# A change to a kernel

A Trainium2 kernel in raw Bass. Each change is traced through the code before it is run; then its result is given, and at the end why.

## The inputs

From the reference program:

~~~python
D_MODEL = 1024
BATCH = 1
SEQ = 1024
DEPTH = 2
N_META = 16
BLK = 128
PAD_LEAD = BLK - N_META
D_MIX = 2 * D_MODEL
N_MIXERS = 4
D_GROUP = D_MIX // N_MIXERS
HEAD_DIM = 64
N_HG = D_GROUP // HEAD_DIM
FOX_HEADS = N_HG
MLA_HEADS = N_HG
MLA_NOPE = HEAD_DIM
MLA_ROPE = 32
MLA_V = HEAD_DIM
MLA_Q_RANK = D_MODEL // 4
MLA_KV_RANK = D_MODEL // 8
DSA_HEADS = N_HG
DSA_KV = 2
IDX_HEADS = 8
IDX_DIM = 64
TOPK_MAX = 256
SWA_HEADS = N_HG
SWA_KV = 2
WINDOW = 128
REL_BUCKETS = 32
REL_MAX_DIST = 128
ROPE_BASE = 10000.0
LN_EPS = 1e-5
RMS_EPS = 1e-6
NEG = -1e30
ALPHA = (2 * DEPTH) ** 0.25
BETA = (8 * DEPTH) ** -0.25
VALUE_COLS = ('a_v', 'c_v', 'd_v')
D_IN = sum(s for _, s in IN_COLS)
kernel_name = 'hymba_fox_mla_dsa_swa_deepnorm'
_drawn_inputs = setup_inputs
def setup_inputs(seed: int = 0) -> dict:
    key = jax.random.key(seed)
    ks = jax.random.split(key, 16)
    f32 = jnp.float32
    col_scale = jnp.asarray(np.concatenate(
        [np.full((s,), BETA if name in VALUE_COLS else 1.0, dtype=np.float32) for name, s in IN_COLS]))
    ukv_scale = jnp.concatenate([jnp.ones((MLA_HEADS, MLA_NOPE), f32),
                                 jnp.full((MLA_HEADS, MLA_V), BETA, f32)], axis=-1).reshape(-1)
    return {
        'x': jax.random.normal(ks[0], (BATCH, SEQ, D_MODEL), f32),
        'meta_tokens': jax.random.normal(ks[1], (N_META, D_MODEL), f32),
        'ln0_g': 1.0 + 0.02 * jax.random.normal(ks[2], (D_MODEL,), f32),
        'ln0_b': 0.02 * jax.random.normal(ks[3], (D_MODEL,), f32),
        'rel_bias': 0.5 * jax.random.normal(ks[4], (REL_BUCKETS, DSA_HEADS + SWA_HEADS), f32),
        'w_in': jax.random.normal(ks[5], (DEPTH, D_MODEL, D_IN), f32) * D_MODEL ** -0.5 * col_scale,
        'b_f': 1.0 + 0.1 * jax.random.normal(ks[6], (DEPTH, FOX_HEADS), f32),
        'mla_gq': 1.0 + 0.02 * jax.random.normal(ks[7], (DEPTH, MLA_Q_RANK), f32),
        'mla_gkv': 1.0 + 0.02 * jax.random.normal(ks[8], (DEPTH, MLA_KV_RANK), f32),
        'w_uq': jax.random.normal(ks[9], (DEPTH, MLA_Q_RANK, MLA_HEADS * (MLA_NOPE + MLA_ROPE)), f32) * MLA_Q_RANK ** -0.5,
        'w_ukv': jax.random.normal(ks[10], (DEPTH, MLA_KV_RANK, MLA_HEADS * (MLA_NOPE + MLA_V)), f32) * MLA_KV_RANK ** -0.5 * ukv_scale,
        'sinks': 0.5 * jax.random.normal(ks[11], (DEPTH, SWA_HEADS), f32),
        'w_out': jax.random.normal(ks[12], (DEPTH, D_MIX, D_MODEL), f32) * D_MIX ** -0.5 * BETA,
        'ln_g': 1.0 + 0.02 * jax.random.normal(ks[13], (DEPTH, D_MODEL), f32),
        'ln_b': 0.02 * jax.random.normal(ks[14], (DEPTH, D_MODEL), f32),
    }
def setup_inputs(seed=0):
    import zlib
    import numpy as np
    out = dict(_drawn_inputs(seed))
    spreads = {}
    factors = {'meta_tokens': 8.0,
     'ln0_g': 2.778,
     'ln0_b': 2.973,
     'rel_bias': 8.0,
     'b_f': 8.0,
     'mla_gq': 8.0,
     'mla_gkv': 8.0,
     'w_uq': 6.925,
     'w_ukv': 4.798,
     'sinks': 8.0}
    for name, (base, spread) in spreads.items():
        noise = np.random.default_rng([zlib.crc32(name.encode()), seed]).standard_normal(out[name].shape)
        drawn = base * np.exp(spread * noise) if base else spread * noise
        out[name] = __import__('jax').numpy.asarray(drawn.astype(out[name].dtype))
    for name, factor in factors.items():
        out[name] = (out[name] * factor).astype(out[name].dtype)
    return out
~~~

## The kernel

This version passes the check below. Parts that the changes do not touch are left out, as marked.

~~~python
from contextlib import ExitStack
# ... lines 2 to 7 stand in the diff
AX = mybir.AxisListType
D_MODEL, SEQ, DEPTH = 1024, 1024, 2
N_META, BLK = 16, 128
PAD = BLK - N_META
NB = SEQ // BLK + 1
NPAD = NB * BLK
NTOK = NPAD - PAD
KT = D_MODEL // BLK
HD, NH = 64, 8
# ... lines 17 to 24 left out
B_SCALE = (HD + ROPE) ** -0.5
# ... lines 26 to 30 left out
LINE = 384
# ... lines 32 to 40 left out
    bank = {8: 0, 7: 0, 6: 2, 5: 0, 4: 1 if br != "I" else 2, 3: 0, 2: 2 if br != "I" else 1, 1: 0, 0: 2}[i]
# ... lines 42 to 46 left out
def pair_slots(br, a):
    if a == 0:
        return [(0, 0)]
    if br == "D":
        return [(2 * a - 2, 9), (2 * a - 1, 7), (2 * a, 8)]
    return [(k, k) for k in range(2 * a)] + [(2 * a, 8)]
# ... lines 53 to 59 stand in the diff
        self.ring = 0
        self.parts = {}
        self.xt_end = {}
        for b in range(NB):
            self.layer_norm(-1, b)
# ... lines 65 to 69 left out
    def add(self, kind, **kw):
        kw["kind"] = kind
        kw["upto"] = dict(self.n)
        self.items.append(kw)
        return kw
    def take(self, key, k=1):
        v = self.n[key]
        self.n[key] += k
        return v
# ... lines 79 to 88 left out
    def pj_groups(self, count, by="act", bank=None):
        out = []
        for _ in range(count):
            g, k = self.take("pj"), self.take("pj_" + by)
            c = bank
            if bank is None:
                c = self.ring
                self.ring = (self.ring + 1) % 4
            out.append((g, c, self.banks([c], ("pj_" + by, k + 1)), k + 1))
        return out
    def mt(self, l, what, **kw):
        self.part(l, self.take("wt"), what, [0, 1, 2], **kw)
    def part(self, l, wt, what, chunks, bank=None, **kw):
# ... lines 102 to 110 stand in the diff
            self.add("ct", l=l, b=NB - 1, cn=NB * l + NB - 1, tg=self.take("tg"))
    def ms(self, l, what):
        self.add("ms", l=l, what=what, ms=self.take("ms"))
    def layer_norm(self, l, b):
        ln = self.take("ln")
        self.add("ln", l=l, b=b, ln=ln, xprev=self.xt_end.get(ln - 2))
    def x_transpose(self, l, b):
        ln = (l + 1) * NB + b
        tg = self.take("tg", 2)
        self.xt_end[ln] = tg + 2
        self.add("xt", l=l, b=b, ln=ln, tg=tg)
    def layer(self, l):
        self.ms(l, "start")
        self.tm(l, "TC")
        cum = self.take("cum")
        rows = [self.row(("cum_stored", 32 * (cum + 1))) for _ in range(2)]
        self.add("cum", l=l, cum=cum, rows=rows, waits=self.banks([0, 1, 2], ("cum_free", cum + 1)))
        self.mt(l, "IK")
        for p in range(4):
            self.mt(l, "IQ", p=p)
            for e in range(2):
                for i in range(2, NB):
                    ix = self.take("ix")
                    k0, n, nb, w, bank = score_shape("I", i)
                    waits = self.banks(range(bank, bank + nb), ("relu_done", ix + 1))
                    row, rwaits = self.row(("acc_done", ix + 1))
                    self.add("ix", l=l, p=p, e=e, i=i, ix=ix, n=n, nb=nb, w=w, bank=bank, waits=waits,
                             row=row, rwaits=rwaits, first=(p == 0 and e == 0), last=(p == 3 and e == 1))
        self.tm(l, "TA")
        self.ms(l, "A")
        self.pending, self.pv_next, self.rec_next = [], None, None
        for h in range(2):
# ... lines 143 to 152 stand in the diff
                self.mt(l, "Q", br="D", p=h // 2)
            self.head(l, "D", h)
        self.flush()
        self.tm(l, "TB")
        self.add("uw", l=l)
# ... lines 158 to 168 stand in the diff
                self.mt(l, "Q", br="C", p=h // 2)
            self.head(l, "C", h)
        self.flush()
        self.add("wo", l=l)
        first = 0 if l < DEPTH - 1 else 1
        for b in range(first, NB):
            yy = self.take("yy")
            bank = 2 * (yy % 2)
            self.add("y", l=l, b=b, yy=yy, bank=bank, waits=self.banks([bank, bank + 1], ("y_free", yy + 1)),
                     first=(b == first))
            self.layer_norm(l, b)
            if l < DEPTH - 1 and b > first:
                self.x_transpose(l, b - 1)
        if l < DEPTH - 1:
# ... lines 183 to 197 stand in the diff
            self.rec_next = None
    def flush(self):
# ... lines 200 to 206 stand in the diff
            hu = self.hunit
            self.hunit += 1
        gwt = self.take("wt") if h % 2 == 0 else None
        nwt = self.take("wt") if br == "A" and h + 1 < NH else None
        for i in ORDER:
            step = self.take("step")
            k0, n, nb, w, bank = score_shape(br, i)
            waits = self.banks(range(bank, bank + nb), ("exp_done", step + 1))
            slots = key_slots(br, i)
            ntg = -(-len(slots) // 4)
            tg = self.take("tg", ntg)
            row, rwaits = self.row(("t_full", tg + ntg))
            a = (i + 1) // 2
            og = self.n["og"]
            if i % 2 or i == 0:
                self.take("og")
            s = dict(l=l, br=br, h=h, i=i, step=step, k0=k0, n=n, nb=nb, w=w, bank=bank, waits=waits,
                     slots=slots, tg=tg, ntg=ntg, row=row, rwaits=rwaits, a=a, og=og, hu=hu, ds=self.take("ds") if br == "D" else None)
# ... lines 225 to 244 left out
def build(nc, t_in, out):
# ... lines 246 to 249 left out
    lines = nc.dram_tensor("lines", (2 * NH, LINE), F32, kind="Internal")
    cumd = [nc.dram_tensor(f"cumd{l}", (2, NH, NPAD), F32, kind="Internal").ap() for l in range(DEPTH)]
    ctx = ExitStack()
    with ctx:
        def sb(name, shape, dt=F32):
# ... lines 255 to 269 stand in the diff
        mix_in = qk[:, 0:4096].rearrange("p (r k t) -> p r k t", r=2, k=16)
        vw = sb("vw", [BLK, KT * 512])
        u_q = vw[:, 0:2048].rearrange("p (k c) -> p k c", k=2)
        u_k = vw[:, 2048:2560]
        u_v = vw[:, 2560:3072]
# ... lines 275 to 281 left out
        score = sb("score", [BLK, so])
        res_in = score[:, 0:2048].rearrange("p (r n) -> p r n", r=2)
        x_new = score[:, 2048:4096].rearrange("p (r n) -> p r n", r=2)
        xT = sb("xT", [BLK, KT, NPAD])
        cT = sb("cT", [BLK, 3, NPAD])
# ... lines 287 to 292 stand in the diff
        ident = sb("ident", [BLK, BLK])
        anti = sb("anti", [BLK, BLK])
        ident_b = sb("ident_b", [BLK, BLK], BF16)
        tri_b = sb("tri_b", [BLK, BLK], BF16)
        upper1 = sb("upper1", [BLK, 4 * BLK])
# ... lines 298 to 304 left out
        gq = small[:, 2:2 + 2 * DEPTH]
        gkv = small[:, 6:6 + DEPTH]
# ... lines 307 to 324 left out
        ps_s = ctx.enter_context(nc.psum_tensor("ps_s", [BLK, 4, 512], F32))
        ps_t = ctx.enter_context(nc.psum_tensor("ps_t", [BLK, 2, 512], F32))
        ps_o = ctx.enter_context(nc.psum_tensor("ps_o", [BLK, 2, 512], F32))
        rtmp = sb("rtmp", [BLK, 348])
        names = """pj_full pj_act pj_dve s_full relu_full relu_done acc_done max_done exp_done es_done
# ... lines 330 to 336 stand in the diff
        mx_st = [sem(f"mx_st{i}") for i in range(4)]
        mb_ld = [sem(f"mb_ld{i}") for i in range(2)]
        r_ld = [sem(f"r_ld{i}") for i in range(2)]
        x_st = [sem(f"x_st{i}") for i in range(2)]
        row_ld = [sem(f"row_ld{i}") for i in range(2)]
        vw_ld = sem("vw_ld")
# ... lines 343 to 346 left out
        w_used, vw_used, head_end, head_of, a_end = {}, {}, {}, {}, {}
        for it in items:
# ... lines 349 to 361 left out
        c_end = {it["l"]: it["step"] + 1 for it in items if it["kind"] == "qk" and it["br"] == "C"}
        gate_ready, at = {}, 0
        for it in items:
            if it["kind"] == "mt" and it["what"] == "G":
# ... lines 366 to 372 stand in the diff
        def tok0(b):
            return 0 if b == 0 else N_META + BLK * (b - 1)
        def col0(b):
            return PAD if b == 0 else BLK * b
# ... lines 377 to 384 left out
        def _(sp):
            for dst, src in ((ident, "ident"), (anti, "anti"), (upper1, "upper1"), (rel, "rel_bias"),
                             (rope_t, "rope_t"), (bf, "b_f")):
                sp.dma_start(dst[:], t_in[src]).then_inc(S["consts"], 16)
# ... lines 389 to 417 left out
            for it in items:
                kind, l = it["kind"], it["l"]
                if kind == "ln":
                    ln, b = it["ln"], it["b"]
                    M = ln_rows(b)
                    if l < 0:
                        if ln >= 2:
                            sp.wait_ge(S["ln_done"], ln - 1)
                        src = t_in["meta_tokens"] if b == 0 else x_dram[0, BLK * (b - 1):BLK * b, :]
                        sp.dma_start(res_in[0:M, ln % 2, :], src).then_inc(r_ld[ln % 2], 16)
                    done = [(ln - 1, b - 1)] if b > (1 if l == DEPTH - 1 else 0) else []
                    if b == NB - 1:
                        done.append((ln, b))
                    for n, c in done:
                        sp.wait_ge(S["ln_done"], n + 1)
                        M = ln_rows(c)
                        dst = resid[l + 1][tok0(c):tok0(c) + M, :] if l < DEPTH - 1 else out[0, BLK * (c - 1):BLK * c, :]
                        sp.dma_start(dst, x_new[0:M, n % 2, :]).then_inc(x_st[n % 2], 16)
                if kind == "ms" and it["what"] == "start":
                    sp.wait_ge(S["ln_done"], it["upto"]["ln"])
                    sp.wait_ge(S["y_free"], it["upto"]["yy"]) if l > 0 else None
                    sp.dma_start(vw[:, 0:KT * 272], t_in["w_tc"][l]).then_inc(vw_ld, 16)
                    if l > 0:
                        sp.wait_ge(S["y_full"], it["upto"]["yy"])
                    for j in range(2):
                        wt = it["upto"]["wt"] + j
                        sp.dma_start(w_ring[:, wt % 2], t_in["w_feat"][l, j]).then_inc(w_ld[wt % 2], 16)
                if kind == "cum":
                    sp.wait_ge(S["pj_full"], vw_used[(l, "TC")])
                    sp.dma_start(vw[:, 0:KT * 512], t_in["w_ta"][l]).then_inc(vw_ld, 16)
                    sp.wait_ge(S["cum_free"], it["cum"] + 1)
                    for j in range(2):
                        sp.dma_start(cumd[l][j], probs[0:NH, it["rows"][j][0], :]).then_inc(S["cum_stored"], 16)
# ... lines 451 to 462 stand in the diff
                        sp.wait_ge(S["s_full"], a_end[(l, h - 2)])
                    sp.dma_start(q_t[h % 2][HD + 1:HD + 2, :], cumd[l][0, h:h + 1, PAD:]).then_inc(row_ld[h % 2], 16)
                    sp.dma_start(k_t[h % 2][HD:HD + 1, :], cumd[l][1, h:h + 1, PAD:]).then_inc(row_ld[h % 2], 16)
                if kind == "mt" and it["last"] and (it["wt"] % MT_PER_LAYER) < MT_PER_LAYER - 2:
                    load_w(it["wt"] + 2)
                if kind == "uw":
                    sp.wait_ge(S["pj_full"], vw_used[(l, "TB")])
# ... lines 470 to 476 stand in the diff
                    tile = "ABCD".index(it["br"]) * 4 + it["h"] // 2
                    sp.wait_ge(S["o_free"], og + 1)
                    sp.dma_start(mixed[l][tile, r0:r0 + HD, c0:c0 + w], mixg[r0:r0 + HD, og % 4, 0:w]
                                 ).then_inc(mx_st[og % 4], 16)
                if kind == "qk" and it["hu"] is not None and it["i"] == NB - 1 and it["hu"] >= 1:
                    load_hankel(it["hu"] + 1)
                if kind == "wo":
                    sp.wait_ge(S["pv_done"], it["upto"]["pv"])
# ... lines 485 to 488 left out
                    for j in range(4):
                        sp.wait_ge(mx_st[j], 16 * len([g for g in range(it["upto"]["og"]) if g % 4 == j]))
                    for j in range(2):
                        sp.wait_ge(x_st[j], 16 * len([n for n in range(it["upto"]["ln"]) if n % 2 == j]))
                if kind == "y":
                    yy, b, ln = it["yy"], it["b"], it["upto"]["ln"]
                    M = ln_rows(b)
# ... lines 496 to 504 left out
        def _(pe):
# ... lines 506 to 510 left out
            for it in items:
                kind, l = it["kind"], it["l"]
                if kind == "xt":
                    M = ln_rows(it["b"])
                    pe.wait_ge(S["ln_done"], it["ln"] + 1)
                    for j in range(2):
                        tg = it["tg"] + j
                        if tg >= 2:
                            pe.wait_ge(S["t_free"], tg - 1)
                        for c in range(4):
                            k = 4 * j + c
                            mm = pe.transpose(ps_t[:, tg % 2, c * BLK:c * BLK + M],
                                              x_new[0:M, it["ln"] % 2, k * BLK:(k + 1) * BLK], ident[0:M, 0:M])
                        mm.then_inc(S["t_full"], 1)
                elif kind == "tm":
                    b, what = it["b"], it["what"]
                    g, bank, free, _ = it["groups"][0]
                    if b == 0:
                        pe.wait_ge(vw_ld, vw_need(l, what))
# ... lines 530 to 540 stand in the diff
                    mm.then_inc(S["pj_full"], 1)
                elif kind == "ct":
                    tg = it["tg"]
                    pe.wait_ge(S["cn_done"], it["cn"] + 1)
                    pe.wait_ge(S["t_free"], tg - 1)
                    for j in range(3):
                        mm = pe.transpose(ps_t[:, tg % 2, j * BLK:(j + 1) * BLK],
                                          cn[:, it["cn"] % 2, j * BLK:(j + 1) * BLK], ident[:])
                    mm.then_inc(S["t_full"], 1)
                elif kind == "cum":
                    pe.wait_ge(S["cum_in"], it["cum"] + 1)
                    waits(pe, it["waits"])
                    for c in range(3):
                        for b in range(3 * c + 3):
                            j = max(b - 3 * c, 0)
                            src = upper1[:, 0:(3 - j) * BLK] if b >= 3 * c else upper1[:, BLK:4 * BLK]
                            mm = pe.matmul(ps_s[0:NH, c, j * BLK:3 * BLK], f3[5][:, b, :], src,
                                           start=(b == 0), stop=True, skip_group_check=(b > 0))
                    mm.then_inc(S["cum_full"], 1)
                elif kind == "mt":
                    wt = it["wt"]
                    pe.wait_ge(w_ld[wt % 2], 16 * (wt // 2 + 1))
                    for (g, bank, free, _), (c0, w) in zip(it["groups"], it["chunks"]):
                        waits(pe, free)
                        for k in range(KT):
                            mm = pe.matmul(ps_s[:, bank, 0:w], w_ring[:, wt % 2, k, :],
                                           xT[:, k, PAD + c0:PAD + c0 + w], start=(k == 0), stop=(k == KT - 1))
                        mm.then_inc(S["pj_full"], 1)
                elif kind == "qb":
                    for (g, bank, free, _), (c0, w) in zip(it["groups"], CHUNKS):
                        waits(pe, free)
                        for k in range(2):
                            mm = pe.matmul(ps_s[:, bank, 0:w], u_q[:, k, it["h"] * BLK:(it["h"] + 1) * BLK],
# ... lines 574 to 591 left out
                elif kind == "qk":
# ... lines 593 to 606 left out
                    for c in range(nb):
# ... lines 608 to 619 left out
                        mm = pe.matmul(dst, qh, kh[:, it["k0"] + c * w:it["k0"] + (c + 1) * w],
                                       start=True, stop=True)
                        for j, (d2, lhs, rhs) in enumerate(extra):
                            mm = pe.matmul(d2, lhs, rhs, start=False, stop=True, skip_group_check=True)
                    mm.then_inc(S["s_full"], 1)
                elif kind == "tp":
                    M = ln_rows(it["i"])
                    pe.wait_ge(S["nrm_done"], it["step"] + 1)
                    for j in range(it["ntg"]):
                        tg = it["tg"] + j
                        pe.wait_ge(S["t_free"], tg - 1)
                        for c, (kb, _) in enumerate(it["slots"][4 * j:4 * j + 4]):
                            mm = pe.transpose(ps_t[:, tg % 2, c * BLK:c * BLK + M],
                                              probs[0:M, it["row"], kb * BLK:(kb + 1) * BLK], ident[0:M, 0:M])
                        mm.then_inc(S["t_full"], 1)
                elif kind == "pv":
# ... lines 636 to 653 stand in the diff
                    M = ln_rows(it["b"])
                    pe.wait_ge(mb_ld[yy % 2], 16 * (yy // 2 + 1))
                    waits(pe, it["waits"])
                    for half in range(2):
                        for k in range(16):
                            if it["first"] and half == 0 and k % 4 == 0:
                                pe.wait_ge(wo_ld[k // 4], 16 * (l + 1))
                            mm = pe.matmul(ps_s[0:M, bank + half, :], mix_in[:, yy % 2, k, 0:M],
                                           w_out[:, k, half * 512:(half + 1) * 512],
                                           start=(k == 0), stop=(k == 15))
                    mm.then_inc(S["y_full"], 1)
        @block.scalar
        def _(act):
            chain = [0]
            def link(ins):
                chain[0] += 1
                ins.then_inc(S["act_chain"], 1)
                act.wait_ge(S["act_chain"], chain[0])
# ... lines 672 to 687 stand in the diff
                    if what == "TC":
# ... lines 689 to 695 stand in the diff
                            act.wait_ge(S["t_full"], ct_end[c - 2])
                        if b == 0:
                            act.wait_ge(S["line_stored"], 32)
                        nc.scalar.activation(cn[:, c % 2, :], ps_s[:, bank, 0:384], ACT.Copy)
                        link(nc.scalar.activation(squares[:, 0:Q_RANK], ps_s[:, bank, 0:Q_RANK], ACT.Square,
                                                  accum_out=cstat[:, c % 2, 0:1]))
# ... lines 702 to 715 stand in the diff
                    act.wait_ge(S["cum_full"], it["cum"] + 1)
                    for j, (row, rw) in enumerate(it["rows"]):
                        waits(act, rw)
                        a = nc.scalar.activation(probs[0:NH, row, :].rearrange("p (c t) -> p c t", c=3),
                                                 ps_s[0:NH, 0:3, 0:3 * BLK], ACT.Copy, scale=(1.0, -1.0)[j])
                    a.then_inc(S["cum_free"], 1)
                elif kind == "mt":
                    what = it["what"]
                    for (g, bank, _, nth), (c0, w) in zip(it["groups"], it["chunks"]):
                        act.wait_ge(S["pj_full"], g + 1)
                        ps = ps_s[:, bank, 0:w]
                        cs = slice(c0, c0 + w)
                        done = S["pj_act"]
                        if what == "IK":
                            act.wait_ge(S["ms_done"], it["upto"]["ms"])
# ... lines 731 to 742 left out
                        elif what == "G":
# ... lines 744 to 746 left out
                            done = S["gate_in"]
# ... lines 748 to 756 left out
                elif kind == "qb":
                    for (g, bank, _, nth), (c0, w) in zip(it["groups"], CHUNKS):
                        act.wait_ge(S["pj_full"], g + 1)
                        nc.scalar.activation(q_t[it["h"] % 2][0:HD, c0:c0 + w], ps_s[0:HD, bank, 0:w], ACT.Copy,
                                             scale=B_SCALE).then_inc(S["half_done"], 1)
# ... lines 762 to 767 left out
                elif kind == "qk":
                    br, i, step = it["br"], it["i"], it["step"]
                    M = ln_rows(i)
                    act.wait_ge(S["max_done"], step + 1)
                    waits(act, it["rwaits"])
                    if br == "D":
                        s0 = NH * l + it["h"]
                        nc.scalar.activation(esink[0:M, step % 4:step % 4 + 1], sink[0:M, s0:s0 + 1], ACT.Exp,
                                             bias=nmax[0:M, step % 4:step % 4 + 1]).then_inc(S["es_done"], 1)
                    off = p_off(br, i)
                    dst = probs[0:M, it["row"], off:off + it["n"]].rearrange("p (c t) -> p c t", c=it["nb"])
                    nc.scalar.activation(dst, ps_s[0:M, it["bank"]:it["bank"] + it["nb"], 0:it["w"]], ACT.Exp,
                                         bias=nmax[0:M, step % 4:step % 4 + 1],
                                         accum_out=psums[0:M, step % 4:step % 4 + 1]).then_inc(S["exp_done"], 1)
                elif kind == "tp":
# ... lines 783 to 798 stand in the diff
            def link(ins):
                chain[0] += 1
                ins.then_inc(S["dve_chain"], 1)
                dve.wait_ge(S["dve_chain"], chain[0])
# ... lines 803 to 806 left out
            dve.tensor_scalar(nsink, sink, -1.0, None, ALU.mult).then_inc(S["small_done"], 1)
            dve.wait_ge(S["line_full"], 1)
            dve.tensor_tensor(line_sb, ps_o[0:NH, :, 0:LINE], lmask, ALU.add).then_inc(S["line_ready"], 1)
# ... lines 810 to 833 left out
            for it in items:
# ... lines 835 to 905 left out
                elif kind == "mt":
                    what = it["what"]
# ... lines 908 to 913 left out
                    if what == "KR":
                        for (g, bank, _, nth), (c0, w) in zip(it["groups"], CHUNKS):
                            dve.wait_ge(S["pj_full"], g + 1)
# ... lines 917 to 920 left out
                            dve.tensor_copy(k_t[1][64:96, cs], k_t[0][64:96, cs]).then_inc(S["pj_dve"], 1)
                    top_ops(l, 2 * len(it["chunks"]))
                elif kind == "qb":
                    for (g, bank, _, nth), (c0, w) in zip(it["groups"], CHUNKS):
                        hcount[0] += 1
                        dve.wait_ge(S["half_done"], hcount[0])
                        q = q_t[it["h"] % 2][64:96, c0:c0 + w]
                        dve.scalar_tensor_tensor(rtmp[64:96, 0:w], ps_s[96:128, bank, 0:w], B_SCALE,
                                                 rope_t[96:128, c0:c0 + w], ALU.mult, ALU.mult)
                        link(dve.scalar_tensor_tensor(q, ps_s[64:96, bank, 0:w], B_SCALE,
# ... lines 931 to 942 stand in the diff
                    if br == "C" and it["h"] == 0 and it["i"] == NB - 1:
                        top_ops(l, TOP_OPS)
                    dve.wait_ge(S["s_full"], step + 1)
                    nm = nmax[0:M, step % 4:step % 4 + 1]
                    m = dve.tensor_reduce(nm, ps_s[0:M, it["bank"]:it["bank"] + it["nb"], 0:it["w"]], AX.XY,
                                          ALU.max, negate=True)
# ... lines 949 to 955 left out
                elif kind == "rec":
                    step = it["step"]
                    M = ln_rows(it["i"])
                    c = slice(step % 4, step % 4 + 1)
                    dve.wait_ge(S["exp_done"], step + 1)
                    if it["br"] == "D":
                        dve.wait_ge(S["es_done"], it["ds"] + 1)
                        link(dve.tensor_tensor(psums[0:M, c], psums[0:M, c], esink[0:M, c], ALU.add))
                    link(dve.reciprocal(rinv[0:M, c], psums[0:M, c]))
                    off = p_off(it["br"], it["i"])
# ... lines 966 to 981 stand in the diff
            def link(ins):
                chain[0] += 1
                ins.then_inc(S["pool_chain"], 1)
                pool.wait_ge(S["pool_chain"], chain[0])
            nc.gpsimd.memset(xT[:, :, 0:PAD], 0.0).then_inc(S["zero_done"], 1)
            pool.wait_ge(S["consts"], 16 * 9)
            pool.wait_ge(S["zero_done"], 1)
            for it in items:
                kind, l = it["kind"], it["l"]
                if kind == "ln":
                    M, r = ln_rows(it["b"]), it["ln"] % 2
                    pool.wait_ge(S["ln_var"], it["ln"] + 1)
                    link(nc.gpsimd.tensor_scalar(rstd[0:M, r, 1:2], mv[0:M, r, 1:2], LN_EPS, None, ALU.add))
# ... lines 995 to 1000 stand in the diff
                    if it["cn"] >= 2:
                        pool.wait_ge(S["cn_done"], it["cn"] - 1)
                    link(nc.gpsimd.tensor_scalar(crs[:, r, 0:1], cstat[:, r, 0:1], 1.0 / Q_RANK, RMS_EPS,
                                                 ALU.mult, ALU.add))
# ... lines 1005 to 1008 left out
                    pool.wait_ge(S["cn_rs"], it["cn"] + 1)
                elif kind == "ms":
                    what = it["what"]
                    if what == "start":
                        if l > 0:
                            pool.wait_ge(S["y_full"], it["upto"]["yy"])
                        link(nc.gpsimd.memset(k_t[0][HD:BLK, :], 0.0))
                        nc.gpsimd.memset(k_t[1][0:HD, :], 0.0).then_inc(S["ms_done"], 1)
                    elif what == "A":
# ... lines 1018 to 1025 stand in the diff
                        for t in (q_t[0], q_t[1], k_t[0], k_t[1]):
                            link(nc.gpsimd.memset(t[HD:HD + 2, :], 1.0))
                        nc.gpsimd.memset(small[:, 200:201], 0.0).then_inc(S["ms_done"], 1)
                    else:
                        pool.wait_ge(S["s_full"], it["upto"]["step"])
# ... lines 1031 to 1033 left out
                    pool.wait_ge(S["ms_done"], it["ms"] + 1)
def p_off(br, i):
    return BLK * (i - 1) if br == "D" and i >= 2 else PAD
def runs(slots):
    out = []
    for c, s in enumerate(slots):
        if out and out[-1][1] + out[-1][2] == s:
            out[-1] = (out[-1][0], out[-1][1], out[-1][2] + 1)
        else:
            out.append((c, s, 1))
    return out
def feature_tiles():
    off, at = {}, 0
# ... lines 1047 to 1055 left out
    for it in Plan().items:
        if it["kind"] == "mt" and it["l"] == 0 and it["wt"] == len(tiles):
# ... lines 1058 to 1119 left out
    t_in = {k[3:]: nc.dram_tensor(k, v.shape, mybir.dt.from_np(v.dtype), kind="ExternalInput").ap()
            for k, v in arrays.items()}
# ... lines 1122 to 1125 left out
~~~

## The check

Each version is built for the chip and then run in the instruction-level simulator with its race detector on. The run must end, and the outputs must be finite and agree with the reference within bounds. A version can fail by a data race, a semaphore race, a deadlock, NaN or inf, wrong values, a read of memory that it has not written, or a refusal by the build. The simulator fills memory that was never written with NaN and refuses most reads of bytes that still belong to an earlier tile.

## Change 1, to the kernel above

~~~diff
--- before.py
+++ after.py
@@ -2,6 +2,7 @@
 import concourse.bass as bass
 from concourse import mybir
 F32 = mybir.dt.float32
+F32R = mybir.dt.float32r
 BF16 = mybir.dt.bfloat16
 ALU = mybir.AluOpType
 ACT = mybir.ActivationFunctionType
@@ -53,7 +54,8 @@
 class Plan:
     def __init__(self):
         self.items = []
-        self.n = dict(pj=0, step=0, ix=0, tg=0, og=0, wt=0, ln=0, cum=0, ms=0, yy=0, pu=0, cn=0, pv=0, ds=0, pj_act=0, pj_dve=0)
+        self.n = dict(pj=0, step=0, ix=0, tg=0, og=0, wt=0, ln=0, cum=0, ms=0, yy=0, pu=0, cn=0, pv=0, ds=0, pj_act=0, pj_dve=0,
+                      th=0, vs=0)
         self.bank_owner = [None] * 4
         self.row_owner = [None] * 3
         self.hunit = 0
@@ -102,9 +104,10 @@
         self.parts[wt] = self.parts.get(wt, 0) + len(chunks)
         self.add("mt", l=l, what=what, wt=wt, chunks=[CHUNKS[c] for c in chunks], last=self.parts[wt] == 3,
                  groups=self.pj_groups(len(chunks), "dve" if what in ("G", "KR") else "act", bank), **kw)
-    def tm(self, l, what):
+    def tm(self, l, what, quad=0):
         for b in range(NB):
-            self.add("tm", l=l, what=what, b=b, groups=self.pj_groups(1), cn=NB * l + b)
+            self.add("tm", l=l, what=what, b=b, groups=self.pj_groups(1, "dve" if what in ("TA", "VB") else "act"),
+                     cn=NB * l + b, quad=quad)
             if what == "TB" and b:
                 self.add("ct", l=l, b=b - 1, cn=NB * l + b - 1, tg=self.take("tg"))
         if what == "TB":
@@ -143,10 +146,15 @@
             self.add("rows", l=l, h=h)
         self.mt(l, "AQK", h=0)
         for h in range(NH):
+            if h == NH // 2:
+                self.flush()
+                self.tm(l, "TA", 1)
             self.head(l, "A", h)
             if h + 2 < NH:
                 self.add("rows", l=l, h=h + 2)
+        self.flush()
         self.ms(l, "D")
+        self.add("vs", l=l, br="D", vs=self.take("vs"))
         self.mt(l, "K", br="D")
         for h in range(NH):
             if h % 2 == 0:
@@ -158,11 +166,16 @@
         self.tm(l, "VB")
         self.mt(l, "KR")
         for h in range(NH):
+            if h == NH // 2:
+                self.flush()
+                self.tm(l, "VB", 1)
             if h % 2 == 0:
                 self.add("kb", l=l, p=h // 2, groups=self.pj_groups(3))
             self.add("qb", l=l, h=h, groups=self.pj_groups(3, "dve"))
             self.head(l, "B", h)
+        self.flush()
         self.ms(l, "C")
+        self.add("vs", l=l, br="C", vs=self.take("vs"))
         self.mt(l, "K", br="C")
         for h in range(NH):
             if h % 2 == 0:
@@ -183,15 +196,20 @@
             self.x_transpose(l, NB - 1)
     def lagged(self):
         s = self.pending.pop(0)
-        self.add("tp", **s)
-        self.values()
+        done = self.values()
+        self.add("tp", th=self.take("th", s["ntg"]), **s)
+        self.output(done)
         if s["i"] % 2 or s["i"] == 0:
             self.pv_next = s
     def values(self):
-        if self.pv_next:
+        done, self.pv_next = self.pv_next, None
+        if done:
             self.take("pv")
-            self.add("pv", **self.pv_next)
-            self.pv_next = None
+            self.add("pv", **done)
+        return done
+    def output(self, done):
+        if done:
+            self.add("po", **done)
     def normalise(self):
         if self.rec_next:
             self.add("rec", **self.rec_next)
@@ -200,7 +218,7 @@
         self.normalise()
         while self.pending:
             self.lagged()
-        self.values()
+        self.output(self.values())
     def head(self, l, br, h):
         hu = None
         if br in "CD":
@@ -255,15 +273,14 @@
             return ctx.enter_context(nc.sbuf_tensor(name, shape, dt))
         def sem(name):
             return ctx.enter_context(nc.semaphore(name))
-        nV, nVC, nPT, nP, nW = NB * 512, NB * 256, 2 * 10 * 256, 3 * NPAD, 2 * KT * BLK
-        arena = sb("arena", [BLK, nV + nVC + nPT + nP + nW])
-        o = 0
-        v_tok = arena[:, o:o + nV].rearrange("p (b c) -> p b c", b=NB); o += nV
-        vc_tok = arena[:, o:o + nVC].rearrange("p (b c) -> p b c", b=NB); o += nVC
-        probs_t = arena[:, o:o + nPT].rearrange("p (g s q) -> p g s q", g=2, s=10); o += nPT
-        probs = arena[:, o:o + nP].rearrange("p (r k) -> p r k", r=3); o += nP
-        w_ring = arena[:, o:o + nW].rearrange("p (s k c) -> p s k c", s=2, k=KT); o += nW
-        w_out = arena[:, 0:16 * D_MODEL].rearrange("p (k n) -> p k n", k=16)
+        with nc.sbuf_tensor("w_out", [BLK, 16, D_MODEL], F32) as w_out:
+            pass
+        v_st = sb("v_st", [BLK, NB, 4, 2 * HD], F32R)
+        pt_hi = sb("pt_hi", [BLK, 10, 256], F32R)
+        pt_lo = sb("pt_lo", [BLK, 10, 256], F32R)
+        vc_tok = sb("vc_tok", [BLK, NB, 256])
+        probs = sb("probs", [BLK, 3, NPAD])
+        w_ring = sb("w_ring", [BLK, 2, KT, BLK])
         qk = sb("qk", [BLK, 4 * NTOK])
         q_t = [qk[:, e * NTOK:(e + 1) * NTOK] for e in range(2)]
         k_t = [qk[:, (2 + e) * NTOK:(3 + e) * NTOK] for e in range(2)]
@@ -287,6 +304,7 @@
         sel = sb("sel", [BLK, so], BF16)
         gate = sb("gate", [BLK, NTOK])
         mixg = sb("mixg", [BLK, 4, 256])
+        o_sum = sb("o_sum", [BLK, 2, 256])
         hankel = sb("hankel", [BLK, 2, 256])
         rope_t = sb("rope_t", [BLK, NTOK])
         cn = sb("cn", [BLK, 2, Q_RANK + KV_RANK])
@@ -330,7 +348,7 @@
                    nrm_done t_full t_free pv_done o_free y_full y_free cum_in cum_full cum_free cum_stored
                    ms_done mask_done ln_var ln_rs ln_done dve_chain pool_chain act_chain half_done gate_in
                    cn_raw cn_rs cn_done consts line_full line_ready line_stored lnp_ld fe_in fe_out top_step
-                   zero_done small_done""".split()
+                   zero_done small_done t_hi v_hi vs_hi vs_done o_half o_read""".split()
         S = {n: sem(n) for n in names}
         w_ld = [sem(f"w_ld{i}") for i in range(2)]
         h_ld = [sem(f"h_ld{i}") for i in range(2)]
@@ -366,7 +384,7 @@
                 at = it["groups"][-1][3]
             if it["kind"] == "pv":
                 gate_ready[it["og"]] = at
-        gcount, hcount = [0], [0]
+        gcount, hcount, vcount = [0], [0], [0]
         f_tmp = cT[:, 0, 1024:1152]
         def ln_rows(b):
             return N_META if b == 0 else BLK
@@ -451,12 +469,13 @@
                 if kind == "ms" and it["what"] == "A":
                     sp.wait_ge(S["ms_done"], it["ms"] + 1)
                     sp.wait_ge(S["cum_stored"], 32 * (l + 1))
-                    sp.wait_ge(S["pj_full"], vw_used[(l, "TA")])
-                    sp.dma_start(vw[:, 0:KT * 384], t_in["w_tb"][l]).then_inc(vw_ld, 16)
                     if l == 0:
                         sp.wait_ge(S["line_stored"], 32)
                         for hu in range(2):
                             load_hankel(hu)
+                if kind == "ms" and it["what"] == "D":
+                    sp.wait_ge(S["pj_full"], vw_used[(l, "TA")])
+                    sp.dma_start(vw[:, 0:KT * 384], t_in["w_tb"][l]).then_inc(vw_ld, 16)
                 if kind == "rows":
                     h = it["h"]
                     if h >= 2:
@@ -470,7 +489,7 @@
                     sp.dma_start(vw[:, 0:2048], t_in["u_q"][l]).then_inc(vw_ld, 16)
                     sp.dma_start(u_k, t_in["u_k"][l]).then_inc(vw_ld, 16)
                     sp.dma_start(u_v, t_in["u_v"][l]).then_inc(vw_ld, 16)
-                if kind == "pv":
+                if kind == "po":
                     og, a = it["og"], it["a"]
                     r0 = HD * (it["h"] % 2)
                     c0, w = (0, N_META) if a == 0 else (N_META + 256 * (a - 1), 256)
@@ -530,11 +549,13 @@
                         pe.wait_ge(S["t_free"], it["upto"]["tg"])
                     waits(pe, free)
                     if what == "VB":
-                        mm = pe.matmul(ps_s[:, bank, 0:512], cT[:, 2, b * BLK:(b + 1) * BLK], u_v,
-                                       start=True, stop=True)
+                        mm = pe.matmul(ps_s[:, bank, 0:256], cT[:, 2, b * BLK:(b + 1) * BLK],
+                                       u_v[:, 256 * it["quad"]:256 * (it["quad"] + 1)], start=True, stop=True)
                     else:
                         n = {"TC": 272, "TA": 512, "TB": 384}[what]
                         wv = vw[:, 0:KT * n].rearrange("p (k n) -> p k n", k=KT)
+                        if what == "TA":
+                            n, wv = 256, wv[:, :, 256 * it["quad"]:256 * (it["quad"] + 1)]
                         for k in range(KT):
                             mm = pe.matmul(ps_s[:, bank, 0:n], xT[:, k, b * BLK:(b + 1) * BLK], wv[:, k, :],
                                            start=(k == 0), stop=(k == KT - 1))
@@ -636,18 +657,15 @@
                     br, h, a, og = it["br"], it["h"], it["a"], it["og"]
                     pe.wait_ge(S["t_free"], it["tg"] + it["ntg"])
                     if og >= 2:
-                        pe.wait_ge(S["o_free"], og - 1)
+                        pe.wait_ge(S["o_read"], og - 1)
+                    pe.wait_ge(S["vs_done"], it["upto"]["vs"]) if it["upto"]["vs"] else None
                     w = N_META if a == 0 else 256
-                    r0 = HD * (h % 2)
                     src = pair_slots(br, a)
                     for j, (kb, slot) in enumerate(src):
-                        if br in "AB":
-                            v = v_tok[:, kb, h * HD:(h + 1) * HD]
-                        else:
-                            c0 = (0 if br == "C" else 128) + HD * (h // (NH // 2))
-                            v = vc_tok[:, kb, c0:c0 + HD]
-                        mm = pe.matmul(ps_o[r0:r0 + HD, og % 2, 0:w], v, probs_t[:, og % 2, slot, 0:w],
-                                       start=(j == 0), stop=(j == len(src) - 1))
+                        v = v_st[:, kb, h % 4 if br in "AB" else h // (NH // 2), :]
+                        pe.matmul(ps_o[:, og % 2, 0:w], v, pt_hi[:, slot, 0:w], start=(j == 0), stop=False)
+                        mm = pe.matmul(ps_o[:, og % 2, 0:w], v, pt_lo[:, slot, 0:w],
+                                       start=False, stop=(j == len(src) - 1))
                     mm.then_inc(S["pv_done"], 1)
                 elif kind == "y":
                     yy, bank = it["yy"], it["bank"]
@@ -672,16 +690,7 @@
             act.wait_ge(S["consts"], 16 * 9)
             for it in items:
                 kind, l = it["kind"], it["l"]
-                if kind == "xt":
-                    b = it["b"]
-                    M = ln_rows(b)
-                    for j in range(2):
-                        tg = it["tg"] + j
-                        act.wait_ge(S["t_full"], tg + 1)
-                        src = ps_t[:, tg % 2, :].rearrange("p (c t) -> p c t", c=4)[:, :, 0:M]
-                        nc.scalar.activation(xT[:, 4 * j:4 * j + 4, col0(b):col0(b) + M], src,
-                                             ACT.Copy).then_inc(S["t_free"], 1)
-                elif kind == "tm":
+                if kind == "tm":
                     b, what = it["b"], it["what"]
                     g, bank, _, nth = it["groups"][0]
                     act.wait_ge(S["pj_full"], g + 1)
@@ -689,7 +698,11 @@
                         nc.scalar.activation(vc_tok[:, b, :], ps_s[:, bank, 0:256], ACT.Copy)
                         nc.scalar.activation(fz[:, b, :], ps_s[:, bank, 256:272], ACT.Copy).then_inc(S["pj_act"], 1)
                     elif what in ("TA", "VB"):
-                        nc.scalar.activation(v_tok[:, b, :], ps_s[:, bank, :], ACT.Copy).then_inc(S["pj_act"], 1)
+                        if it["upto"]["pv"]:
+                            act.wait_ge(S["pv_done"], it["upto"]["pv"])
+                        nc.scalar.activation(v_st[:, b, :, 0:HD],
+                                             ps_s[:, bank, 0:256].rearrange("p (h d) -> p h d", h=4),
+                                             ACT.Copy).then_inc(S["v_hi"], 1)
                     else:
                         c = it["cn"]
                         if c >= 2:
@@ -702,14 +715,21 @@
                         nc.scalar.activation(squares[:, 0:KV_RANK], ps_s[:, bank, Q_RANK:384], ACT.Square,
                                              accum_out=cstat[:, c % 2, 1:2]).then_inc(S["pj_act"], 1)
                         act.wait_ge(S["pj_act"], nth)
-                elif kind == "ct":
-                    tg, b = it["tg"], it["b"]
-                    act.wait_ge(S["t_full"], tg + 1)
-                    for j in range(3):
-                        gain = gq[:, 2 * l + j:2 * l + j + 1] if j < 2 else gkv[:, l:l + 1]
-                        a = nc.scalar.activation(cT[:, j, b * BLK:(b + 1) * BLK], ps_t[:, tg % 2, j * BLK:(j + 1) * BLK],
-                                                 ACT.Copy, scale=gain)
-                    a.then_inc(S["t_free"], 1)
+                elif kind == "vs":
+                    act.wait_ge(S["pv_done"], it["upto"]["pv"])
+                    c0 = 0 if it["br"] == "C" else 128
+                    nc.scalar.activation(v_st[:, :, 0:2, 0:HD],
+                                         vc_tok[:, :, c0:c0 + 128].rearrange("p b (h d) -> p b h d", h=2),
+                                         ACT.Copy).then_inc(S["vs_hi"], 1)
+                elif kind == "po":
+                    og = it["og"]
+                    w = N_META if it["a"] == 0 else 256
+                    r0 = HD * (it["h"] % 2)
+                    act.wait_ge(S["pv_done"], og + 1)
+                    if og >= 2:
+                        act.wait_ge(S["o_free"], og - 1)
+                    nc.scalar.activation(o_sum[r0:r0 + HD, og % 2, 0:w], ps_o[HD - r0:2 * HD - r0, og % 2, 0:w],
+                                         ACT.Copy, scale=0.5).then_inc(S["o_half"], 1)
                 elif kind == "cum":
                     act.wait_ge(S["fe_in"], it["cum"] + 1)
                     nc.scalar.activation(fw[:, 2, :], fw[:, 1, :], ACT.Exp, scale=-1.0).then_inc(S["fe_out"], 1)
@@ -783,16 +803,16 @@
                     i, og = it["i"], it["og"]
                     M = ln_rows(i)
                     c0 = BLK if (i and i % 2 == 0) else 0
-                    if og >= 2:
-                        act.wait_ge(S["pv_done"], og - 1)
+                    if it["upto"]["pv"]:
+                        act.wait_ge(S["pv_done"], it["upto"]["pv"])
                     act.wait_ge(S["ms_done"], it["upto"]["ms"])
                     for j in range(it["ntg"]):
                         tg = it["tg"] + j
                         act.wait_ge(S["t_full"], tg + 1)
                         for c, slot, k in runs([s for _, s in it["slots"][4 * j:4 * j + 4]]):
                             src = ps_t[:, tg % 2, c * BLK:(c + k) * BLK].rearrange("p (k t) -> p k t", k=k)[:, :, 0:M]
-                            a = nc.scalar.activation(probs_t[:, og % 2, slot:slot + k, c0:c0 + M], src, ACT.Copy)
-                        a.then_inc(S["t_free"], 1)
+                            a = nc.scalar.activation(pt_hi[:, slot:slot + k, c0:c0 + M], src, ACT.Copy)
+                        a.then_inc(S["t_hi"], 1)
         @block.vector
         def _(dve):
             chain = [0]
@@ -931,12 +951,52 @@
                                                       rope_t[64:96, c0:c0 + w], ALU.mult, ALU.mult))
                         dve.tensor_tensor(q, q, rtmp[64:96, 0:w], ALU.add).then_inc(S["pj_dve"], 1)
                         dve.wait_ge(S["pj_dve"], nth)
+                elif kind == "xt":
+                    b = it["b"]
+                    M = ln_rows(b)
+                    for j in range(2):
+                        tg = it["tg"] + j
+                        dve.wait_ge(S["t_full"], tg + 1)
+                        src = ps_t[:, tg % 2, :].rearrange("p (c t) -> p c t", c=4)[:, :, 0:M]
+                        dve.tensor_copy(xT[:, 4 * j:4 * j + 4, col0(b):col0(b) + M], src).then_inc(S["t_free"], 1)
+                elif kind == "vs":
+                    c0 = 0 if it["br"] == "C" else 128
+                    dve.wait_ge(S["vs_hi"], it["vs"] + 1)
+                    dve.tensor_tensor(v_st[:, :, 0:2, HD:2 * HD],
+                                      vc_tok[:, :, c0:c0 + 128].rearrange("p b (h d) -> p b h d", h=2),
+                                      v_st[:, :, 0:2, 0:HD].bitcast(F32), ALU.subtract).then_inc(S["vs_done"], 1)
+                elif kind == "tm" and it["what"] in ("TA", "VB"):
+                    (g, bank, _, nth), b = it["groups"][0], it["b"]
+                    vcount[0] += 1
+                    dve.wait_ge(S["v_hi"], vcount[0])
+                    dve.tensor_tensor(v_st[:, b, :, HD:2 * HD],
+                                      ps_s[:, bank, 0:256].rearrange("p (h d) -> p h d", h=4),
+                                      v_st[:, b, :, 0:HD].bitcast(F32), ALU.subtract).then_inc(S["pj_dve"], 1)
+                elif kind == "tp":
+                    i = it["i"]
+                    M = ln_rows(i)
+                    c0 = BLK if (i and i % 2 == 0) else 0
+                    for j in range(it["ntg"]):
+                        tg = it["tg"] + j
+                        dve.wait_ge(S["t_hi"], it["th"] + j + 1)
+                        for c, slot, k in runs([s for _, s in it["slots"][4 * j:4 * j + 4]]):
+                            src = ps_t[:, tg % 2, c * BLK:(c + k) * BLK].rearrange("p (k t) -> p k t", k=k)[:, :, 0:M]
+                            t = dve.tensor_tensor(pt_lo[:, slot:slot + k, c0:c0 + M], src,
+                                                  pt_hi[:, slot:slot + k, c0:c0 + M].bitcast(F32), ALU.subtract)
+                        t.then_inc(S["t_free"], 1)
                 elif kind == "ct":
                     c = it["cn"]
+                    tg, b = it["tg"], it["b"]
                     dve.wait_ge(S["cn_rs"], c + 1)
                     dve.tensor_scalar(cn[:, c % 2, 0:Q_RANK], cn[:, c % 2, 0:Q_RANK], crs[:, c % 2, 0:1], None, ALU.mult)
                     dve.tensor_scalar(cn[:, c % 2, Q_RANK:384], cn[:, c % 2, Q_RANK:384], crs[:, c % 2, 1:2], None,
                                       ALU.mult).then_inc(S["cn_done"], 1)
+                    dve.wait_ge(S["t_full"], tg + 1)
+                    for j in range(3):
+                        gain = gq[:, 2 * l + j:2 * l + j + 1] if j < 2 else gkv[:, l:l + 1]
+                        t = dve.tensor_scalar(cT[:, j, b * BLK:(b + 1) * BLK], ps_t[:, tg % 2, j * BLK:(j + 1) * BLK],
+                                              gain, None, ALU.mult)
+                    t.then_inc(S["t_free"], 1)
                 elif kind == "qk":
                     br, step = it["br"], it["step"]
                     M = ln_rows(it["i"])
@@ -966,16 +1026,14 @@
                     p = probs[0:M, it["row"], off:off + it["n"]]
                     dve.tensor_scalar(p, p, rinv[0:M, c], None, ALU.mult).then_inc(S["nrm_done"], 1)
                     top_ops(l, 1)
-                elif kind == "pv":
-                    og, a = it["og"], it["a"]
+                elif kind == "po":
+                    og = it["og"]
+                    w = N_META if it["a"] == 0 else 256
                     r0 = HD * (it["h"] % 2)
-                    c0, w = (0, N_META) if a == 0 else (N_META + 256 * (a - 1), 256)
-                    dve.wait_ge(S["pv_done"], og + 1)
-                    if og >= 4:
-                        dve.wait_ge(mx_st[og % 4], 16 * (og // 4))
-                    dve.wait_ge(S["pj_dve"], gate_ready[og])
-                    dve.scalar_tensor_tensor(mixg[r0:r0 + HD, og % 4, 0:w], ps_o[r0:r0 + HD, og % 2, 0:w], 0.5,
-                                             gate[r0:r0 + HD, c0:c0 + w], ALU.mult, ALU.mult).then_inc(S["o_free"], 1)
+                    dve.wait_ge(S["o_half"], og + 1)
+                    dve.scalar_tensor_tensor(o_sum[r0:r0 + HD, og % 2, 0:w], ps_o[r0:r0 + HD, og % 2, 0:w], 0.5,
+                                             o_sum[r0:r0 + HD, og % 2, 0:w], ALU.mult, ALU.add
+                                             ).then_inc(S["o_read"], 1)
         @block.gpsimd
         def _(pool):
             chain = [0]
@@ -995,6 +1053,16 @@
                     nc.gpsimd.tensor_tensor(rstd[0:M, r, 0:1], rstd[0:M, r, 1:2], halfneg[0:M, :],
                                             ALU.pow).then_inc(S["ln_rs"], 1)
                     pool.wait_ge(S["ln_rs"], it["ln"] + 1)
+                elif kind == "po":
+                    og, a = it["og"], it["a"]
+                    r0 = HD * (it["h"] % 2)
+                    c0, w = (0, N_META) if a == 0 else (N_META + 256 * (a - 1), 256)
+                    pool.wait_ge(S["o_read"], og + 1)
+                    if og >= 4:
+                        pool.wait_ge(mx_st[og % 4], 16 * (og // 4))
+                    pool.wait_ge(S["pj_dve"], gate_ready[og])
+                    nc.gpsimd.tensor_tensor(mixg[r0:r0 + HD, og % 4, 0:w], o_sum[r0:r0 + HD, og % 2, 0:w],
+                                            gate[r0:r0 + HD, c0:c0 + w], ALU.mult).then_inc(S["o_free"], 1)
                 elif kind == "tm" and it["what"] == "TB":
                     r = it["cn"] % 2
                     pool.wait_ge(S["pj_act"], it["groups"][0][3])
@@ -1018,8 +1086,9 @@
                         pool.wait_ge(S["relu_full"], it["upto"]["ix"])
                         pool.wait_ge(S["cum_stored"], 32 * (l + 1))
                         link(nc.gpsimd.memset(probs[:, :, 0:PAD], 0.0))
-                        link(nc.gpsimd.memset(probs_t[:, :, 8, 0:BLK], 0.0))
-                        link(nc.gpsimd.memset(probs_t[:, :, 9, BLK:2 * BLK], 0.0))
+                        for pt in (pt_hi, pt_lo):
+                            link(nc.gpsimd.tensor_scalar(pt[:, 8, 0:BLK], ident[:], 0.0, None, ALU.mult))
+                            link(nc.gpsimd.tensor_scalar(pt[:, 9, BLK:2 * BLK], ident[:], 0.0, None, ALU.mult))
                         link(nc.gpsimd.memset(q_t[0][HD:BLK, :], 0.0))
                         link(nc.gpsimd.memset(q_t[1][HD:BLK, :], 0.0))
                         link(nc.gpsimd.memset(k_t[1][HD:BLK, :], 0.0))
~~~

### Trace

1. Hunks in order.
- `F32R` added.
- Counters `th`, `vs`.
- `tm` takes `quad`; TA and VB groups are freed by `pj_dve`.
- A and B flush at h == 4 and add a second `tm`; `vs` items before D and C.
- `lagged` emits pv, tp, po; `values`/`output`/`flush` follow.
- `arena` removed: `w_out` is allocated and released, then `v_st`, `pt_hi`, `pt_lo` (F32R), `vc_tok`, `probs`, `w_ring`; `o_sum` added.
- Semaphores `t_hi v_hi vs_hi vs_done o_half o_read`; `vcount`.
- SP: the `w_tb` load moves to ms "D"; the `mixed` store moves to po.
- PE: TA/VB write 256 columns; pv does hi and lo matmuls into `ps_o[:, og % 2, 0:w]`.
- ACT: xt and ct copies removed; `v_st` hi, vs, po added; tp writes `pt_hi`.
- DVE: xt, vs, tm, tp, ct, po evacuations.
- Pool: po gate multiply; zeroing through `tensor_scalar`.

2. Space and aliasing. Per partition: `v_st` 9·4·128·4 = 18432, `pt_hi` and `pt_lo` 10240 each, `vc_tok` 9216, `probs` 13824, `w_ring` 8192, total 70144 bytes. The old arena was (4608+2304+5120+3456+2048)·4 = 70144. Only `o_sum`, 2048 bytes, is growth; the full total cannot be formed. `w_out` needs 65536 bytes and, released on exit, is covered by the six new tensors, ending inside `w_ring` (61952 to 70144), as before.

3. Does the `w_out` load overrun live users? SP has `sp.wait_ge(S["pv_done"], it["upto"]["pv"])` after the last flush. The last pv waits `t_free` for its DVE tp, which reads `pt_hi`, `ps_t` after ACT and the transposes of `probs`. The last po touches `ps_o`, `o_sum`, `mixg` and `gate`, none aliased. Layer 1 TC writes `vc_tok` after PE's matmul, behind the y matmuls that read `w_out`.

4. Bytes under new names. After layer 0's `w_out` load, layer 1 reads need fresh writes. `v_st`: TA writes `[:, b, :, 0:HD]` and `[HD:2*HD]` for b = 0..8, all 128 partitions. `pt`: pv reads columns 0:256 of slots k < 2a and slot 8; the odd block writes columns 0:128, the even block 128:256, and `pt[:, 8, 0:BLK]`, `pt[:, 9, BLK:2*BLK]` are rewritten at each ms "A". For a = 0 only 0:16 is written and read. `key_slots` and `ORDER` are left out. `vc_tok`, `probs[:, :, 0:PAD]` are rewritten each layer.

5. Single `pt` buffer. Plan order in `lagged`: pv of the previous pair, tp, po. For pair og: tp(even), tp(odd) sets `pv_next`; next `lagged` emits pv(og), so the following tp has `upto["pv"]` = og+1, and ACT's `act.wait_ge(S["pv_done"], it["upto"]["pv"])` holds its `pt_hi` write until pv(og) completes. DVE's `pt_lo` write waits `t_hi` ≥ th+j+1, which follows it. `th=self.take("th", s["ntg"])` returns the base; ACT increments once per j, so first tp with ntg 3 gives waits 1, 2, 3. PE's pv waits `t_free` ≥ tg+ntg, now incremented by DVE after the last `pt_lo` write; every `t_free` increment (xt, ct, tp) is on DVE in tg order.

6. PSUM pairs. `ps_t[tg % 2]`: ACT reads, then `t_hi`, then DVE reads, then `t_free` lets PE rewrite. The Trainium skill, PSUM — Partial Sum Buffer, states that ScalarE and VectorE reads of one bank and quadrant collide too; `t_hi` is on ACT's last run, so they are serial. `ps_s` for TA/VB: `v_hi` orders the same pair; `vcount` counts one per TA/VB item, matching ACT. `ps_o[og % 2]`: ACT waits `pv_done` ≥ og+1, DVE waits `o_half` ≥ og+1, PE waits `o_read` ≥ og-1 before reuse: og = 2 needs `o_read` ≥ 1, po(0) done.

7. `o_sum`. For r0 = 0 ACT copies `ps_o[64:128]`·0.5 to `o_sum[0:64]`, DVE adds `ps_o[0:64]`·0.5; for r0 = 64 the halves swap. Sum is 0.5·(v_hi+v_lo)ᵀ(p_hi+p_lo), the earlier value. ACT rewrites slot og % 2 after `o_free` ≥ og-1, Pool's read of og-2. The DVE op has one PSUM input. The passing qb code already crosses partitions on DVE; ACT's 64-to-0 shift starts on a quadrant boundary on both operands.

8. `gate` reader moved to Pool and later in the plan. Does the G write for the next head pair overrun it? `gate_ready` keys on pv items. The DVE wait before the G write lies in lines 908 to 913, left out; the verdict does not rest on it.

9. Deadlock check of the new order. PE: pv(og), then tp. pv(og) needs `t_free` of earlier tps and `o_read` of po(og-2), both earlier in every queue. ACT's tp waits `pv_done` for an earlier item; DVE's ct waits `t_full` after giving `cn_done`, which PE needs first. ACT's po waits `o_free` from Pool, whose po(og-2) waits `mx_st` of og-6 and `pj_dve` ≥ `gate_ready`, all earlier items. No cycle appears.

10. `v_st` reuse. ACT's TA quad 1 waits `pv_done` ≥ `upto["pv"]` after the flush, so heads 0..3 are finished. Is DVE's lo write ordered before the first pv of head 4? pv waits `t_free` from a DVE tp issued after the nine tm writes, and these carry `pj_dve`; bank reuse by PE waits on `pj_dve` for score banks 0..2. Group on bank 3 is covered by DVE queue order behind `t_free`; many linked DVE ops lie between. For vs: `vs_hi`, then `vs_done` ≥ `upto["vs"]` on PE; layer 0 D needs 1, C 2, layer 1 3, 4. ACT's vs reads `vc_tok`, written by ACT long before with `pj_act` waited by PE in between.

11. `vw` loads. `w_tb` now waits `vw_used[(l, "TA")]`, needing the quad 1 end; order of `vw_ld` increments is unchanged (tc, ta, tb, u). `vw_used` is built in left-out lines. VB quad 1 reads `u_v` and `cT[:, 2]` mid-B.

12. Operand legality. Matmul operands are both F32R, output 128 partitions by 256 fp32, within one bank; `start` only on the first. All F32R writers are engine ops with F32R output; the Pool zeroing reads `ident`·0.0, finite. Pool touches SBUF only. Whether GpSimd may write float32r, the Trainium skill does not say.

13. Removed ACT xt block: its `t_full` wait and `t_free` increment move intact to DVE; `pe.wait_ge(S["t_free"], it["upto"]["tg"])` still guards `xT` readers. `cT` likewise.

14. Weighing. No printed line gives a certain fault. Possible ones, in order: a build refusal over F32R writes or 2 KiB growth; a race on `gate` from the later Pool read; a read refused through the `w_out` aliasing. The riskiest new access is the single-buffer `pt_hi` write, closed by `act.wait_ge(S["pv_done"], it["upto"]["pv"])`. The forecast is a pass.

Verdict before the run: it passes the check (chance of passing: 57 in 100).

### Result

The version failed with a data race.

~~~text
RaceCondition: Serialization hazard (Pool instruction with Q7 core 0 reading SBUF partitions 64-79 then Pool instruction with Q7 core 4 reading SBUF partitions 64-79): the earlier instruction is Pool instruction #124 and engine Pool is only synchronized with Pool instructions through #122 when the current instruction issues; two Q7 cores both reading, or both writing, the same 16 SBUF partitions at the same time can corrupt data and hang the Pool engine (seen on trn2 hardware). Make the Pool engine wait for the earlier instruction's completion before it issues the current one.
Earlier instruction:
I-34094 :  PL TensorTensor wait:S[pj_dve]>=42 out=[dt.float32@mixg_set+66304:[[1024, 64], [1, 256]]] in=[dt.float32@o_sum_set+33024:[[512, 64], [1, 256]], dt.float32@gate_set+67088:[[1040, 64], [1, 256]]] op=AluOpType.mult  update:S[o_free]++1
Current instruction:
I-34096 :  PL TensorScalarPtr wait:S[pj_act]>=64 out=[dt.float32@small_set+100:[[256, 128], [1, 1]]] in=[dt.float32@small_set+96:[[256, 128], [1, 1]], 0.00390625, 0.000001] op0=AluOpType.mult reverse0=False op1=AluOpType.add reverse1=False apply_transpose=False is_tensor_scalar_addr=False is_scalar_tensor_tensor=False is_tensor_tensor_scan=False negate_second_output=False  update:S[pool_chain]++1
~~~

## Trying a fix

The message names two Pool reads with no completion wait between them: #124 multiplies `o_sum` by `gate`, and a `crs` `tensor_scalar` of a TB item follows, with Pool synchronized only through #122. Change 1 put the `po` multiply on Pool. For odd `h`, `r0` is 64; cores count from the operand's start partition, so core 0 reads 64-79. The TB operation starts at partition 0 on 128 partitions, so core 4 reads 64-79. Its `pj_act` >= 64 does not cover `o_free`; `pj_dve` >= 42 belongs to #124. The printed `ln`, TB and `ms` branches end in a wait for their own last increment; `po` does not. A wait on `o_free` at its end covers every following Pool instruction, whereas one before the TB operation would leave `ms` and `ln` exposed.

~~~diff
--- before.py
+++ after.py
@@ -1064,4 +1064,5 @@
                     nc.gpsimd.tensor_tensor(mixg[r0:r0 + HD, og % 4, 0:w], o_sum[r0:r0 + HD, og % 2, 0:w],
                                             gate[r0:r0 + HD, c0:c0 + w], ALU.mult).then_inc(S["o_free"], 1)
+                    pool.wait_ge(S["o_free"], og + 1)
                 elif kind == "tm" and it["what"] == "TB":
                     r = it["cn"] % 2
~~~

Each `po` adds one to `o_free`, in `og` order, so `og + 1` is reached exactly when this multiply completes. The next Pool instruction then cannot overlap it, whatever its start partition. The wait is on an instruction already issued, so it adds no cycle, and it takes no memory. The remaining risk is a fault hidden behind this one, above all `gate` being rewritten before Pool's later read, which rests on left-out lines. A pass is more likely than not. Chance of passing: 70 in 100.

The patched version passed the check.

The run confirms that Pool's completion wait on its own multiply removes the reported hazard, and the check found no second fault behind it; the patched version was not run on a chip. The patch cures the fault and keeps all of change 1. It gives up any overlap between a `po` multiply and the next Pool instruction, including pairs with equal start partitions. The try goes too far in saying that a wait before the TB operation would leave `ms` and `ln` exposed. Every `ln` that follows a `po` waits for a `y` result, and SP reaches the `wo` waits on `mx_st`, and so on `o_free`, of all earlier `po` items before it comes to `y`. The memsets of ms "D" and "C" stand in lines left out, so the printed code does not settle whether a wait at TB alone would do.

## Why change 1 failed

The deciding rule comes from the message: two Q7 cores may not both read, or both write, the same 16 partitions at the same time. The Trainium skill, GPSIMD Engine Reference, states that consecutive Pool instructions are no barrier between the cores. Before change 1 the gate multiply ran on VectorE, and the printed Pool instructions were closed by `link` or by a wait on their own semaphore. The message reports corruption and hangs seen on trn2.

The trace in hindsight. No step visited the Pool neighbours of the added multiply. Steps 7 and 9 checked only its incoming waits and the users of `o_free`; step 12 checked only whether Pool's operands are legal and finite. The pattern stands in the printed Pool block: `link` and the waits on `ln_rs`, `cn_rs`, `ms_done` and `zero_done` each follow Pool instructions, while the new `po` branch had none.

Step 14's "No printed line gives a certain fault" was therefore false, and the step named the wrong riskiest access. Its other suspicions (an F32R refusal, a `gate` race, the `w_out` aliasing) concern lines that stand unchanged in the patched version, and the check reported none of them. Steps 4, 8 and 10 also hold a false sentence that did not decide the result. Step 4 gives the slots that pv reads as k < 2a and 8, but for branch D and a > 0 `pair_slots` returns slots 9, 7 and 8. Step 8 says that the verdict does not rest on the wait before the G write, but a pass needs that write ordered after Pool's read of `gate`. Step 10 limits the scores to banks 0..2, but block 6 of branch A has 16 + 6·128 = 784 key columns and starts at bank 2 (`6: 2`), so it also takes bank 3. The byte sums of step 2 recount correctly.

To carry over. When work is moved onto GpSimd, check that a wait or an explicit drain on Pool covers the new instruction's completion before any later Pool instruction in which a different Q7 core reads the same 16 partitions that the new one reads, or writes the same 16 that it writes. Make the same check against the Pool instructions before it. Operands that overlap but start at different partitions bring this about.
